# A change to a kernel

A Trainium2 kernel in raw Bass. Each change is traced through the code before it is run; then its result is given, and at the end why.

## The inputs

From the reference program:

~~~python
D_MODEL = 2048
BATCH = 1
SEQ = 256
DEPTH = 1
CHUNK = 64
N_MIXERS = 3
HEAD_DIM = 64
ROPE_THETA = 10000.0
MAX_START_FRAME = 4096
RMS_EPS = 1e-6
SUBLN_EPS = 1e-5
MASK_VALUE = -1e30
SWA_WINDOW = 128
SWA_WINDOW_CHUNKS = SWA_WINDOW // CHUNK
SWA_Q_HEADS = D_MODEL // HEAD_DIM
SWA_KV_HEADS = 8
SWA_GROUP = SWA_Q_HEADS // SWA_KV_HEADS
DIFF_HEADS = D_MODEL // (2 * HEAD_DIM)
DIFF_Q_BLOCK = 128
RWKV_HEAD = 64
RWKV_HEADS = D_MODEL // RWKV_HEAD
RWKV_DECAY_LORA = 96
RWKV_AAA_LORA = 96
RWKV_GATE_LORA = 256
RWKV_LNX_EPS = 64e-5
FFN_HIDDEN = ((8 * D_MODEL // 3 + 255) // 256) * 256
N_SWA_LAYERS = (DEPTH + N_MIXERS - 1) // N_MIXERS
N_DIFF_LAYERS = (DEPTH + N_MIXERS - 2) // N_MIXERS
N_RWKV_LAYERS = DEPTH // N_MIXERS
kernel_name = "hybrid_swa_diff_rwkv7_adaln_sandwich"
~~~

The reference program's inputs, by name, type and shape:

~~~text
x: float32 [1, 256, 2048]
c: float32 [1, 2048]
positions: int32 [1, 256]
mod_w: float32 [1, 2048, 12288]
mod_b: float32 [1, 12288]
norm_g: float32 [1, 4, 2048]
ffn_w_in: float32 [1, 2048, 11264]
ffn_w_out: float32 [1, 5632, 2048]
swa_w_qkv: float32 [1, 2048, 3072]
swa_w_o: float32 [1, 2048, 2048]
swa_sinks: float32 [1, 32]
diff_w_qkv: float32 [0, 2048, 6144]
diff_w_o: float32 [0, 2048, 2048]
diff_lambda: float32 [0, 4, 64]
diff_subln_g: float32 [0, 128]
rwkv_mu: float32 [0, 6, 2048]
rwkv_w_rkv: float32 [0, 3, 2048, 2048]
rwkv_w_o: float32 [0, 2048, 2048]
rwkv_w0: float32 [0, 2048]
rwkv_w1: float32 [0, 2048, 96]
rwkv_w2: float32 [0, 96, 2048]
rwkv_a0: float32 [0, 2048]
rwkv_a1: float32 [0, 2048, 96]
rwkv_a2: float32 [0, 96, 2048]
rwkv_g1: float32 [0, 2048, 256]
rwkv_g2: float32 [0, 256, 2048]
rwkv_k_k: float32 [0, 2048]
rwkv_k_a: float32 [0, 2048]
rwkv_r_k: float32 [0, 32, 64]
rwkv_lnx_g: float32 [0, 2048]
rwkv_lnx_b: float32 [0, 2048]
~~~

## The kernel

This version passes the check below. Parts that the changes do not touch are left out, as marked.

~~~python
from contextlib import ExitStack
import concourse.bass as bass
from concourse import mybir
P = 128
F32 = mybir.dt.float32
F32R = mybir.dt.float32r
I32 = mybir.dt.int32
ACT = mybir.ActivationFunctionType
ALU = mybir.AluOpType
AX = mybir.AxisListType
D = 2048
T = 256
HB = T // P
KT = D // P
N = 512
NB = D // N
HD = 64
HALF = HD // 2
CHUNK = 64
QH = D // HD
# ... lines 21 to 23 left out
FB = F // N
# ... lines 25 to 30 left out
MHALF = D // 2
# ... lines 32 to 38 left out
PI_IN = 3.1415925
TWO_PI = (6.28125, 0.0019350051879882812, 3.0199188e-07)
# ... lines 41 to 47 stand in the diff
        def sem(name):
            return ctx.enter_context(nc.semaphore(name))
# ... lines 50 to 56 left out
        cb = sb("cb", [P, D])
# ... lines 58 to 66 left out
        ones = sb("ones", [P, P])
        gcol = sb("gcol", [P, 4, KT])
        mbias = sb("mbias", [P, 6 * KT])
        modT = sb("modT", [P, 6 * KT])
        acol = sb("acol", [P, KT])
        vcol = sb("vcol", [P, KT])
# ... lines 73 to 86 left out
        def at(name, kb, shape, dt=F32):
            return nc.alloc_sbuf_tensor_at(name, shape, dt, offset=base + int(kb * 1024))
# ... lines 89 to 92 left out
        freq = at("freq", 73.5, [P, HALF])
        ccol = at("ccol", 64, [P, KT])
        ccz = at("ccz", 78, [P, KT, 32])
        gacc = at("gacc", 67, [P, 2, N])
        graw = [at(f"graw{s}", 8 * s, [P, GP * N])[:, :] for s in range(GRING)]
        oThi = at("oThi", 0, [P, KT, T], F32R)
        oTlo = at("oTlo", 16, [P, KT, T], F32R)
        qs = at("qs", 32, [P, HB, N])
        qs0 = at("qs0", 70, [P, HB, N])
        q1a, q1b, q1c = (at(f"q1{e}", kb, [P, HB, N]) for e, kb in (("a", 74), ("b", 32), ("c", 36)))
        qr = at("qr", 36, [P, HB, N])
# ... lines 104 to 109 stand in the diff
        vS = at("vS", 60, [P, KVW])
        pS = at("pS", 62, [P, 2, 2, 4, P])
        pT = at("pT", 70, [P, 2, 2, N])
        whi_g = at("whi_g", 0, [P, WP, N], F32R)
        wlo_g = at("wlo_g", 16, [P, WP, N], F32R)
        whi_in = at("whi_in", 0, [P, 2, WP, N], F32R)
        wlo_in = at("wlo_in", 16, [P, 2, WP, N], F32R)
# ... lines 117 to 123 stand in the diff
        guT = at("guT", 0, [P, FT, T])
        diag3 = at("diag3", 44, [P, 8, P])
        sg = at("sg", 72, [P, HB, N])
        gu = at("gu", 76, [P, HB, N])
        ps = ctx.enter_context(nc.psum_tensor("ps", [P, 8, N], F32))
# ... lines 129 to 131 left out
        w_loaded = [sem(f"w_loaded{s}") for s in range(WRING)]
        hi_done, lo_half, lo_done = sem("hi_done"), sem("lo_half"), sem("lo_done")
        pe_done = sem("pe_done")
        m_loaded = [sem(f"m_loaded{s}") for s in range(MRING)]
        g_loaded = [sem(f"g_loaded{s}") for s in range(GRING)]
        gate_loaded = [sem(f"gate_loaded{s}") for s in range(2)]
        late_loaded = [sem(f"late_loaded{s}") for s in range(4)]
        acc_step = sem("acc_step")
        cz_zero, g_step, g_evac, reduced, mod_added = (
            sem(n) for n in ("cz_zero", "g_step", "g_evac", "reduced", "mod_added"))
        cb_in, g_in, gain_in, cb_pe = sem("cb_in"), sem("g_in"), sem("gain_in"), sem("cb_pe")
        c_in, k_in, x_in, x1_in = sem("c_in"), sem("k_in"), sem("x_in"), sem("x1_in")
        consts = sem("consts")
        id_zero, id_done = sem("id_zero"), sem("id_done")
        silu_c = sem("silu_c")
        setup = sem("setup")
        sines = sem("sines")
        tables = sem("tables")
        xsq, xms, xrs, xn, xt, nT_done = (sem(n) for n in ("xsq", "xms", "xrs", "xn", "xt", "nT_done"))
        a1, hf_done, hhi_done, h_ready = (sem(n) for n in ("a1", "hf_done", "hhi_done", "h_ready"))
        half_done, half_evac = sem("half_done"), sem("half_evac")
        q1_pe, q1_evac, q1_add, q1_sum = sem("q1_pe"), sem("q1_evac"), sem("q1_add"), sem("q1_sum")
        rope_a, rope_b, rope_c = sem("rope_a"), sem("rope_b"), sem("rope_c")
        zeros, v_shift = sem("zeros"), sem("v_shift")
        qk_pe, qT_done, kT_done = sem("qk_pe"), sem("qT_done"), sem("kT_done")
        sc_pe, rmax, m_ready, es_sum, es_done = (
            sem(n) for n in ("sc_pe", "rmax", "m_ready", "es_sum", "es_done"))
        p_exp, den_sum, r_ready, p_act = (
# ... lines 160 to 165 stand in the diff
        hf2, hhi2, h2_ready, a2 = (sem(n) for n in ("hf2", "hhi2", "h2_ready", "a2"))
        nq_done, f3_done, h3_hi, h3_ready = sem("nq_done"), sem("f3_done"), sem("h3_hi"), sem("h3_ready")
        f_half, silu_done, gu_done, gu_pe, guT_done = (
            sem(n) for n in ("f_half", "silu_done", "gu_done", "gu_pe", "guT_done"))
        gk_hi, gk_lo = sem("gk_hi"), sem("gk_lo")
        y2_bank, y2sq, y2sum, y2ms, y2rs, y2_step, y2_gated, y2_diag, y2_pe, y2_act, stored = (
            sem(n) for n in ("y2_bank", "y2sq", "y2sum", "y2ms", "y2rs", "y2_step", "y2_gated", "y2_diag", "y2_pe", "y2_act", "stored"))
# ... lines 173 to 176 left out
        def split_of(q, s):
# ... lines 178 to 180 left out
            if g in (36, 37):
                e = slice(8 * (g - 36), 8 * (g - 35))
                return [t[:, e].rearrange("p (w a) t -> p w (a t)", w=WP) for t in (hThi, hTlo)]
            if g == 40:
                return whi_m, wlo_m
# ... lines 186 to 191 stand in the diff
        @block.sync
        def _(sp):
            def load_w(q, s, src, first=False):
# ... lines 195 to 197 left out
                sp.dma_start(raw[:, s], src).then_inc(w_loaded[s], 16)
            def load_g(n, j):
# ... lines 200 to 202 left out
                sp.dma_start(graw[p % GRING], mod_h[n, j]).then_inc(g_loaded[p % GRING], 16)
            def load_m(n, j):
# ... lines 205 to 207 left out
                src = mod_w[bass.ds(4 * (n - 4 if isinstance(n, int) and n < 8 else n - 8) + f, 1), :,
                            half * MHALF:(half + 1) * MHALF]
                sp.dma_start(mraw[:, j % 4], src.rearrange("a p k -> p (a k)")).then_inc(m_loaded[j % 4], 16)
            def block_src(w, r, col):
                return w[bass.ds(col, 1), r].rearrange("a p t n -> p (a t) n")
            sp.dma_start(ccol[:, :], cT).then_inc(c_in, 16)
            sp.dma_start(cb[0:1, :], crow).then_inc(cb_in, 16)
            def load_first_w(g):
                load_w(g // 4, g % 4, block_src(w_qkv, g // 4, (NB, 0, NB + 1, 1)[g % 4]), first=g < 4)
            def load_block(g):
                if g < 24:
                    src = block_src(w_qkv, g % 4, g // 4 - 2)
                elif g < 40:
                    n, k = WO_ORDER[g - 24]
                    src = block_src(w_o, k, n)
                elif g < 56:
                    c, r = F_FIRST[g - 40]
                    src = block_src(w_in, r, (0, FB, 1, FB + 1)[c])
                else:
                    src = block_src(w_in, g - 56, 2)
# ... lines 228 to 330 left out
            with sp.Fori(0, FT // 4) as i:
                for s in range(4):
                    src = w_out.rearrange("(k s p) (a n) -> s p k a n", p=P, s=4, n=N)[s][:, bass.ds(i, 1)]
# ... lines 334 to 341 left out
        def _(act):
            A = nc.scalar.activation
            def hi(q, s):
# ... lines 345 to 354 left out
                A(split_of(q, s)[0], raw[:, s], ACT.Copy).then_inc(hi_done, 1)
            act.dma_start(mbias[:], modbT).then_inc(g_in, 16)
            for b in range(HB):
                act.dma_start(x0[:, b], x[b * P:(b + 1) * P, :]).then_inc(x_in, 16)
            act.dma_start(gcol[:], gT).then_inc(gain_in, 16)
            for dst, src in ((posi, pos), (freq, invf), (sinkp, sinks)):
                act.dma_start(dst[:], src).then_inc(k_in, 16)
# ... lines 362 to 371 left out
            for b in range(HB):
                act.wait_ge(xrs, b + 1)
# ... lines 374 to 383 stand in the diff
                    A(nT[:, 4 * r:4 * r + 4, b * P:(b + 1) * P],
                      ps[:, X_BANKS[4 * b + r]].rearrange("p (k t) -> p k t", t=P), ACT.Copy).then_inc(nT_done, 1)
            def half_ready(sig, count, q, b):
                if b == 0:
                    act.wait_ge(sig, count)
                else:
                    act.wait_ge(pe_done, 4 * q + 4)
            def q1_part(c, b):
# ... lines 392 to 395 left out
                A((q1a, q1b, q1c)[c][:, b], ps[:, 6 + c % 2], ACT.Copy).then_inc(q1_evac, 1)
            def kqv_out(e, b):
# ... lines 398 to 400 left out
                A((qs, qs0, vr)[e][:, b], ps[:, 2 * e + b], ACT.Copy).then_inc(half_evac, 1)
            sums_out(0)
            hi(0, 0)
            for c in range(4):
                act.wait_ge(hf_done, c + 1)
                A(hThi[:, 4 * c:4 * c + 4], nT[:, 4 * c:4 * c + 4], ACT.Copy).then_inc(hhi_done, 1)
# ... lines 407 to 460 left out
            def evac_q(i, b):
                if b == 0:
                    act.wait_ge(rope_c, i + 1)
                half_ready(half_done, i + 2, 2 + i, b)
                A(qs[:, b], ps[:, b], ACT.Copy).then_inc(half_evac, 1)
# ... lines 466 to 474 left out
            act.wait_ge(half_evac, 6)
# ... lines 476 to 489 left out
            evac_q(2, 0)
            hi_of(20)
# ... lines 492 to 497 stand in the diff
            normalise(1, 0)
            normalise(1, 1)
            hi_of(23)
            pT_out(1)
            qT_out(2)
# ... lines 503 to 508 stand in the diff
            evac_q(3, 1)
            hi_of(25)
            normalise(2, 0)
# ... lines 512 to 523 stand in the diff
                    act.wait_ge(half_evac, 10 + 2 * w + b + 1)
                    if w or b:
# ... lines 526 to 538 left out
            hi_of(30)
# ... lines 540 to 563 stand in the diff
            hi_of(39)
# ... lines 565 to 568 left out
            def squares_x1(b):
                for e in range(4):
                    cs = slice(e * N, (e + 1) * N)
# ... lines 572 to 583 left out
            def h2_hi(n):
# ... lines 585 to 590 left out
                A(hThi[:, 4 * r:4 * r + 4, b * P:(b + 1) * P],
                  hf[:, n % 2].rearrange("p (k t) -> p k t", t=P), ACT.Copy).then_inc(hhi2, 1)
# ... lines 593 to 633 left out
            A(guT[:, 0:4, 0:P], ps[:, 2].rearrange("p (k t) -> p k t", t=P), ACT.Copy).then_inc(guT_done, 1)
            hi(14, 0)
            def f1(i, tail):
                q = 10 + 2 * i
                for u in range(2):
                    for s in range(4):
# ... lines 640 to 642 left out
                        if u == 0 and s == 1:
                            act.wait_ge(gu_pe, 2 * i - 1)
                            A(guT[:, bass.ds(4 * i - 4, 4), 0:P],
                              ps[:, 6].rearrange("p (k t) -> p k t", t=P), ACT.Copy).then_inc(guT_done, 1)
                        if u == 0 and s == 3:
                            act.wait_ge(gu_done, 2 * i)
                            for b in range(HB):
# ... lines 650 to 656 stand in the diff
                    act.wait_ge(guT_done, 2 * (FB - 1))
                A(hThi[:, s], guT[:, bass.ds(4 * i + s, 1)].rearrange("p k t -> p (k t)"),
                  ACT.Copy).then_inc(gk_hi, 1)
# ... lines 660 to 663 left out
            A(guT[:, 4 * FB - 4:4 * FB, 0:P], ps[:, 6].rearrange("p (k t) -> p k t", t=P),
              ACT.Copy).then_inc(guT_done, 1)
# ... lines 666 to 682 left out
                  accum_out=ssq[:, n // NB, n % NB:n % NB + 1]).then_inc(y2sq, 1)
# ... lines 684 to 690 stand in the diff
                A(x1[:, b, 3 * N:], ps[:, b], ACT.Copy).then_inc(y2_act, 1)
# ... lines 692 to 700 left out
        def _(dve):
# ... lines 702 to 720 left out
            count = [0]
# ... lines 722 to 827 left out
            def max_and_sinks(i, x):
# ... lines 829 to 842 left out
                V.tensor_tensor(esink[:, x].rearrange("p u t -> p (u t)"),
                                negm[:, x].rearrange("p u t -> p (u t)"),
                                sinkp[:, 16 * i + 8 * x:16 * i + 8 * x + 8], ALU.add).then_inc(es_sum, 1)
            def denominator(i, u):
                dve.wait_ge(p_exp, 2 * i + u + 1)
                dve.wait_ge(es_done, 2 * i + u + 1)
                V.tensor_tensor(den[:, u], den[:, u], esink[:, u], ALU.add).then_inc(den_sum, 1)
                dve.wait_ge(den_sum, 2 * i + u + 1)
                V.reciprocal(den[:, u], den[:, u]).then_inc(r_ready, 1)
            def oT_lo(i):
                for x in range(2):
                    dve.wait_ge(oThi_done, 2 * i + x + 1)
                    hi4 = oThi[:, 4 * i:4 * i + 4, x * P:(x + 1) * P]
# ... lines 856 to 866 stand in the diff
                next(turned)
# ... lines 868 to 870 left out
            keys = rope_parts(0, half_evac, 2, qs, kr[:])
# ... lines 872 to 874 left out
            first_q = rope_parts(1, half_evac, 4, qs0, qr[:])
# ... lines 876 to 902 left out
            mods(42, 1)
# ... lines 904 to 910 stand in the diff
            mods(46, 1)
# ... lines 912 to 917 left out
            denominator(2, 1)
# ... lines 919 to 928 stand in the diff
            max_and_sinks(3, 1)
# ... lines 930 to 938 left out
            oT_lo(3)
# ... lines 940 to 966 stand in the diff
                V.tensor_scalar(stat[:, 6 + b:7 + b], ssq[:, b, 3:4], 1.0 / D, stat[:, 4 + b:5 + b], ALU.mult,
                                ALU.add).then_inc(yms, 1)
            def residual(b):
                dve.wait_ge(z_done, 3 + b)
                dve.wait_ge(yrs, 2 * b + 1)
                for e in range(4):
                    cs = slice(e * N, (e + 1) * N)
                    V.scalar_tensor_tensor(x1[:, b, cs], y[:, b, cs], rstd[:, b:b + 1], x1[:, b, cs], ALU.mult,
                                           ALU.add).then_inc(x1_done, 1)
# ... lines 976 to 980 left out
                V.tensor_reduce(stat[:, b:b + 1], ssq[:, b], AX.X, ALU.add).then_inc(ychain, 1)
                dve.wait_ge(ychain, 3 + b)
                V.tensor_scalar(stat[:, 8 + b:9 + b], stat[:, b:b + 1], 1.0 / D, RMS_EPS, ALU.mult,
                                ALU.add).then_inc(yms, 1)
            def norm_x1(b):
                dve.wait_ge(yrs, 2 * b + 2)
                for e in range(2 - b):
                    cs = slice(e * D // 2, (e + 1) * D // 2)
                    V.tensor_scalar(y[:, b, cs], x1[:, b, cs], rstd[:, 2 + b:3 + b], None,
                                    ALU.mult).then_inc(n2_dve, 1)
# ... lines 991 to 1011 left out
            dve.wait_ge(half_evac, 14)
            dve.wait_ge(ysq, 4)
            gate(slice(0, 2 * N), 2)
# ... lines 1015 to 1021 stand in the diff
            dve.wait_ge(ychain, 2)
            dve.wait_ge(acc_step, MPN * 10)
            V.scalar_tensor_tensor(acol[:, 0:12], modT[:, 4 * KT:4 * KT + 12], 1.0, gcol[:, 2, 0:12], ALU.add,
                                   ALU.mult).then_inc(a2, 1)
# ... lines 1026 to 1082 left out
            def f1(i, with_mod, tail):
# ... lines 1084 to 1096 left out
                for b in range(HB):
# ... lines 1098 to 1102 left out
                    V.tensor_tensor(gu[:, b], sg[:, b], ps[:, 2 + b], ALU.mult).then_inc(gu_done, 1)
            def gk_low(i, s):
                dve.wait_ge(gk_hi, 4 * i + s + 1)
                V.tensor_tensor(hTlo[:, s], guT[:, bass.ds(4 * i + s, 1)].rearrange("p k t -> p (k t)"),
                                hThi[:, s].bitcast(F32), ALU.subtract).then_inc(gk_lo, 1)
# ... lines 1108 to 1114 stand in the diff
            f1(FB - 1, False, True)
            dve.wait_ge(gu_pe, 2 * FB)
# ... lines 1117 to 1119 left out
            def f2(i, end=False):
                for s in range(4):
# ... lines 1122 to 1124 left out
                    elif not end:
# ... lines 1126 to 1131 left out
            def gated_y2(b, *es):
                for e in es:
                    dve.wait_ge(y2sq, NB * b + e + 1)
                    V.tensor_tensor(gated(b, e), ps[:, NB * b + e], grow[:, e * N:(e + 1) * N],
                                    ALU.mult).then_inc(y2_gated, 1)
            def mean_y2(b):
                dve.wait_ge(y2sq, NB * (b + 1))
                V.tensor_reduce(stat[:, 2 + b:3 + b], ssq[:, b], AX.X, ALU.add).then_inc(y2sum, 1)
                dve.wait_ge(y2sum, b + 1)
                V.tensor_scalar(stat[:, 10 + b:11 + b], stat[:, 2 + b:3 + b], 1.0 / D, RMS_EPS, ALU.mult,
                                ALU.add).then_inc(y2ms, 1)
# ... lines 1143 to 1158 left out
        def _(pool):
# ... lines 1160 to 1170 left out
            def diagonals(dst, rnd):
                G.tensor_tensor(dst[:], ident[:].unsqueeze(1).broadcast_to([P, 8, P]),
                                vcol[:, bass.ds(8 * rnd, 8)].unsqueeze(2).broadcast_to([P, 8, P]),
                                ALU.mult).then_inc(diag_done, 1)
            def load_gate(p):
                if p >= 28:
                    pool.wait_ge(pe_done, p - 4)
                    pool.dma_start(glate[p % 4], mod_h[p // GP, p % GP]).then_inc(late_loaded[p % 4], 16)
# ... lines 1179 to 1184 left out
                pool.dma_start(graw[(1, 3)[p % 2]], mod_h[p // GP, p % GP]).then_inc(gate_loaded[p % 2], 16)
# ... lines 1186 to 1196 left out
            load_gate(27)
            load_gate(28)
# ... lines 1199 to 1208 stand in the diff
                inv_root(rstd[:, dst:dst + 1], stat[:, src:src + 1], yrs)
            rstds(0)
            rstds(1)
# ... lines 1212 to 1220 stand in the diff
            pool.wait_ge(y2ms, 2)
            inv_root(rstd[:, 5:6], stat[:, 11:12], y2rs)
        @block.tensor
        def _(pe):
            mm = nc.tensor.matmul
# ... lines 1226 to 1236 left out
            def project(q, s, hT, lT, bank, half_sig, bank_free=None, slot=None, halves=(0, 1), ends=(0, 3),
                        tiles=range(WP)):
                r = s if slot is None else slot
                for b in halves:
                    if s == ends[0] and bank_free is not None:
                        pe.wait_ge(bank_free[0], bank_free[1] + b)
                    for t in tiles:
# ... lines 1244 to 1246 left out
                        last = three(ps[:, bank + b], hT[:, k, b * P:(b + 1) * P], lT[:, k, b * P:(b + 1) * P],
                                     q, r, t, s == ends[0] and t == 0, s == ends[1] and t == WP - 1)
                    if s == ends[1] and b == 0:
                        last.then_inc(half_sig, 1)
                if 1 in halves and WP - 1 in tiles:
                    last.then_inc(pe_done, 1)
            def turn(dst, src):
                return nc.tensor.transpose(dst, src, ident[:, :])
            def sums(n, js):
                for j in js:
                    p = GP * n + j
                    pe.wait_ge(g_loaded[p % GRING], 16 * (p // GRING + 1))
                    if n >= 2 and j == 0:
                        pe.wait_ge(mod_added, n - 1)
                        pe.wait_ge(q1_evac, 2 * n - 2)
                    for t in range(4):
# ... lines 1263 to 1284 stand in the diff
                    if j == 0:
                        pe.wait_ge(oT_ready, 8)
                for t in range(4):
                    last = mm(ps[32 * t:32 * t + 32, bank], ccz[:, 4 * j + t],
                              src[:, t * N:(t + 1) * N], start=j == 0, stop=j == GP - 1)
                last.then_inc(g_step, 1)
            pe.wait_ge(consts, 1)
            pe.wait_ge(cb_in, 16)
            for e in range(NB):
                mm(ps[:, e], ones[0:1, :], cb[0:1, e * N:(e + 1) * N], start=True, stop=True).then_inc(cb_pe, 1)
# ... lines 1295 to 1298 left out
            for b in range(HB):
                pe.wait_ge(xn, b + 1)
                for r in range(4):
                    if 4 * b + r >= 6:
                        pe.wait_ge(nT_done, 4 * b + r - 5)
                    for t in range(4):
                        last = turn(ps[:, X_BANKS[4 * b + r], t * P:(t + 1) * P], x0[:, b, (4 * r + t) * P:(4 * r + t + 1) * P])
                    last.then_inc(xt, 1)
                sums(0, (2 + b,))
            columns(0)
            def last_q(c, b):
# ... lines 1310 to 1313 left out
                for t in range(WP):
# ... lines 1315 to 1317 left out
                    last = three(ps[:, 6 + (b if c == 3 else c % 2)], hThi[:, k, b * P:(b + 1) * P],
# ... lines 1319 to 1336 left out
            def p_turn(i):
                for x in range(2):
                    for u in range(2):
                        pe.wait_ge(p_act, 4 * i + 2 * x + u + 1)
                        for t in range(4):
                            last = turn(ps[:, 2 + 2 * x + u, t * P:(t + 1) * P], pS[:, x, u, t])
                        last.then_inc(pt_pe, 1)
            def k_turn():
                pe.wait_ge(rope_c, 1)
                pe.wait_ge(half_evac, 4)
                for i in range(4):
                    for b in range(HB):
                        last = turn(ps[:, 2 + i // 2, (2 * (i % 2) + b) * P:(2 * (i % 2) + b + 1) * P],
# ... lines 1350 to 1352 left out
            def q_turn(i):
# ... lines 1354 to 1358 left out
                for pr in range(4):
                    for b in range(HB):
                        last = turn(ps[:, 2 + pr // 2, (2 * (pr % 2) + b) * P:(2 * (pr % 2) + b + 1) * P],
# ... lines 1362 to 1364 left out
            def scores(i):
# ... lines 1366 to 1370 left out
                for x in range(2):
                    for y2 in range(2):
                        c = 2 * x + y2
                        keys = slice(max(c - 1, 0) * CHUNK, (c + 1) * CHUNK)
                        for w in range(2):
                            for u in range(2):
                                rows = slice(u * HD, (u + 1) * HD)
                                t = 2 * y2 + w
                                last = mm(ps[:, 2 + 2 * x + u, t * P:t * P + keys.stop - keys.start],
                                          qT[rows, c, 2 * w:2 * w + 2].rearrange("p m q -> p (m q)"),
                                          kT[rows, i, keys], start=True, stop=True)
                    last.then_inc(sc_pe, 1)
            def outputs(i):
# ... lines 1384 to 1386 left out
                for x in range(2):
                    for y2 in range(2):
                        c = 2 * x + y2
                        for u in range(2):
                            cols = slice((2 * i + u) * HD, (2 * i + u + 1) * HD)
                            o = ps[u * HD:(u + 1) * HD, 4 + x].rearrange("p (m t) -> p m t", m=4)
                            v = (vr[0:CHUNK, 0, cols], vr[:, 0, cols], vS[:, cols], vr[:, 1, cols])[c]
                            rows = slice(0, CHUNK if c == 0 else P)
                            last = mm(o[:, :, y2 * CHUNK:(y2 + 1) * CHUNK], v,
                                      pT[rows, x, u, y2 * 256:(y2 + 1) * 256], start=True, stop=True)
                    last.then_inc(pv_pe, 1)
            def q_block(g, halves=(0, 1)):
                project(g // 4, g % 4, hThi, hTlo, 0, half_done, (half_evac, 1 if g < 20 else 7), halves=halves)
            def o_block(g, halves=(0, 1), ends=(0, 3), tiles=range(WP)):
                n, k = WO_ORDER[g - 24]
# ... lines 1402 to 1408 stand in the diff
            project(3, 3, hThi, hTlo, 4, half_done, slot=2, halves=(0,))
            k_turn()
# ... lines 1411 to 1416 left out
            gate_sums(16)
            q_block(16, (1,))
            q_block(17, (0,))
            gate_sums(17)
            q_block(17, (1,))
            gate_sums(18)
# ... lines 1423 to 1427 left out
            gate_sums(19)
            q_block(19, (0,))
            scores(1)
# ... lines 1431 to 1437 stand in the diff
            p_turn(1)
            gate_sums(22)
# ... lines 1440 to 1442 left out
            gate_sums(23)
            q_block(22, (1,))
# ... lines 1445 to 1451 stand in the diff
            o_block(24, (0,))
            gate_sums(27)
            o_block(24, (1,))
# ... lines 1455 to 1461 stand in the diff
            scores(3)
            o_block(26, (1,))
            o_block(27)
            o_block(28)
            o_block(29, (0,))
            p_turn(3)
# ... lines 1468 to 1492 stand in the diff
            def norm_turn(b, rs):
                for r in rs:
# ... lines 1495 to 1501 left out
                    for t in range(4):
                        k = 4 * r + t
                        last = turn(ps[:, H2_BANKS[n], t * P:(t + 1) * P], y[:, b, k * P:(k + 1) * P])
                    last.then_inc(n2_pe, 1)
# ... lines 1506 to 1512 stand in the diff
            norm_turn(0, (2, 3))
            def gu_turn(i, bank=6):
                for b in range(HB):
                    pe.wait_ge(gu_done, 2 * (i - 1) + b + 1)
                    for t in range(4):
                        last = turn(ps[:, bank + b, t * P:(t + 1) * P], gu[:, b, t * P:(t + 1) * P])
                    last.then_inc(gu_pe, 1)
# ... lines 1520 to 1535 left out
            def f1(i, tail):
# ... lines 1537 to 1539 left out
                    if s == 1:
                        gu_turn(i)
# ... lines 1542 to 1551 stand in the diff
            gu_turn(FB)
            def f2(i, first, end):
# ... lines 1554 to 1556 left out
                def part(s, b):
                    tok = slice(b * P, (b + 1) * P)
                    for n in range(NB):
                        if b == 0 and n % 2 == 0:
                            split_ready(G_F2 // 4 + i, s, n // 2)
                        if first and s == 0 and b == 0 and n == 0:
                            pe.wait_ge(silu_done, 2 * FB)
# ... lines 1564 to 1570 stand in the diff
                                     first and s == 0, end and s == 3)
                        if end and s == 3:
                            last.then_inc(y2_bank, 1)
                    return last
                for s in range(2 if end else 4):
                    hidden_ready(s)
                    for b in range(HB):
                        last = part(s, b)
                    last.then_inc(pe_done, 1)
# ... lines 1580 to 1589 left out
            for b in range(HB):
# ... lines 1591 to 1593 left out
                mm(ps[:, b], ident[:, :], x1[:, b, 3 * N:], start=True, stop=False)
                pe.wait_ge(y2_diag, b + 1)
                pe.wait_ge(y2_gated, NB * (b + 1))
                mm(ps[:, b], diag3[:, b], gated(b, 3), start=False, stop=True).then_inc(y2_pe, 1)
# ... lines 1598 to 1601 left out
PE_FREES = {12: 8, 14: 11, 36: 24, 37: 24, 38: 35, 39: 36, 40: 35, 41: 37, 42: 38, 43: 40, 44: 42, 45: 43}
# ... lines 1603 to 1608 stand in the diff
MOD_DVE, MOD_ACT = (0, 4, 5), (1, 2, 6)
def kernel(**inputs):
    import numpy as np
# ... lines 1612 to 1614 left out
    def cols(a):
        return np.ascontiguousarray(a.reshape(-1, P).T)
    def blocks(w):
        a = np.asarray(w)[0]
# ... lines 1619 to 1623 left out
    invf = (np.float32(1.0) / np.power(np.float32(10000.0), power)).astype(np.float32)
    heads = np.arange(QH).reshape(4, 2, 4).transpose(0, 2, 1).reshape(-1)
    rows = (heads[:, None] * HD + np.arange(HD)).reshape(-1)
    sinks = np.asarray(inputs["swa_sinks"])[0].reshape(4, 2, 2, 2).transpose(3, 0, 1, 2)
    sinks = np.broadcast_to(sinks[:, None, :, None, :, None], (2, CHUNK, 4, 2, 2, 2, 2)).reshape(P, 2 * QH)
    w_qkv = np.array(inputs["swa_w_qkv"])
    w_qkv[..., :D] = w_qkv[..., rows]
    w_o = np.asarray(inputs["swa_w_o"])[:, rows]
    arrays = {
        "x": x,
        "crow": np.ascontiguousarray(np.asarray(inputs["c"]).reshape(1, D)),
        "cT": cols(inputs["c"][0]),
        "mod_h": np.concatenate([np.asarray(inputs["mod_w"])[0][:, a:a + D].reshape(GP, 4, P, 4, N)
                                 .transpose(3, 0, 2, 1, 4).reshape(4, GP, P, 4 * N) for a in (0, 2 * D)]),
        "pos": np.ascontiguousarray(np.asarray(inputs["positions"])[0].reshape(HB, P).T),
        "invf": np.ascontiguousarray(np.broadcast_to(invf, (P, HALF))),
# ... lines 1640 to 1646 stand in the diff
        "w_in": blocks(inputs["ffn_w_in"]),
        "w_out": np.ascontiguousarray(inputs["ffn_w_out"][0]),
# ... lines 1649 to 1654 left out
    args.append(nc.dram_tensor("out_0", (T, D), mb.dt.float32, kind="ExternalOutput").ap())
    build(nc, *args)
    r = run(nc, [feed], core_ids=[0])
    return r.results[0]["out_0"].reshape(1, T, D)
~~~

## The check

Each version is built for the chip and then run in the instruction-level simulator with its race detector on. The run must end, and the outputs must be finite and agree with the reference within bounds. A version can fail by a data race, a semaphore race, a deadlock, NaN or inf, wrong values, a read of memory that it has not written, or a refusal by the build. The simulator fills memory that was never written with NaN and refuses most reads of bytes that still belong to an earlier tile. The race detector takes semaphore waits and drains, with what follows from them, as order. Queue order serves between TensorE's matmuls and transposes, except in the row-tile case below; on another engine it does not order a compute instruction's write after an earlier compute instruction's read, whatever the distance. It also counts as data races, when nothing orders them, two engines on one PSUM bank and 32-partition quadrant, reads included; two matmuls from different row tiles of one tiling mode into one bank and quadrant; and two Pool instructions in which different Q7 cores both read or both write the same 16 partitions, the cores being counted from each operand's start partition. A wait on an engine's compute instruction covers its earlier compute instructions. Most reads of SBUF or PSUM bytes last written under another tensor's name are refused, padding included.

## Change 1, to the kernel above

~~~diff
--- before.py
+++ after.py
@@ -41,7 +41,7 @@
 ROUND = 12582912.0
 def after(q, s, n=1):
     return q + (s + n) // 4, (s + n) % 4
-def build(nc, x, crow, cT, mod_h, pos, invf, mod_w, modbT, gT, w_qkv, w_o, sinks, w_in, w_out, out):
+def build(nc, x, crow, cT, mod_h, pos, invf, mod_w, modbT, gbias, gT, grows, w_qkv, w_o, sinks, w_in, w_out, out):
     with ExitStack() as ctx:
         def sb(name, shape, dt=F32):
             return ctx.enter_context(nc.sbuf_tensor(name, shape, dt))
@@ -104,6 +104,7 @@
         rtmp = at("rtmp", 40, [P, HB, N])
         kr = at("kr", 44, [P, HB, KVW])
         gacc2 = at("gacc2", 44, [P, 2, N])
+        gacc3 = at("gacc3", 42, [P, N])
         qT = at("qT", 48, [P, 4, 4, CHUNK])
         kT = at("kT", 52, [P, 4, T])
         vr = at("vr", 56, [P, HB, KVW])
@@ -117,7 +118,6 @@
         y = at("y", 32, [P, HB, D])
         x1 = at("x1", 48, [P, HB, D])
         grow = at("grow", 64, [P, D])
-        diag1 = at("diag1", 72, [P, 8, P])
         junk = at("junk", 76, [P, N])
         hf = at("hf", 76, [P, 2, 4 * P])
         nq3 = at("nq3", 72, [P, 4, T])
@@ -160,6 +160,8 @@
             sem(n) for n in ("p_exp", "den_sum", "r_ready", "p_act"))
         pt_pe, pt_act = sem("pt_pe"), sem("pt_act")
         pv_pe, oThi_done, oT_ready = sem("pv_pe"), sem("oThi_done"), sem("oT_ready")
+        bias_in = [sem(f"bias_in{s}") for s in range(4)]
+        rows_in, rows_pe, rows_done = sem("rows_in"), sem("rows_pe"), sem("rows_done")
         vc, diag_done, diag_pe, grow_done = sem("vc"), sem("diag_done"), sem("diag_pe"), sem("grow_done")
         ysq, ychain, yms, yrs, z_done = sem("ysq"), sem("ychain"), sem("yms"), sem("yrs"), sem("z_done")
         x1_done, x1sq, n2_act, n2_dve, n2_pe, hf2_act = (sem(n) for n in ("x1_done", "x1sq", "n2_act", "n2_dve", "n2_pe", "hf2_act"))
@@ -186,6 +188,8 @@
             if g in (41, 42, 43):
                 return ((whi[:, 0], wlo[:, 0]), (whi[:, 1], wlo[:, 1]), (whi_in[:, 0], wlo_in[:, 0]))[g - 41]
             return whi[:, s % 2], wlo[:, s % 2]
+        def gate_acc(n):
+            return (gacc2[:, 0], gacc2[:, 1], gacc3[:, :], gacc2[:, 0])[n - 4]
         def piece_of(j):
             return 2 * (j // 4) + j % 2, j // 2 % 2
         block = ctx.enter_context(nc.Block())
@@ -374,10 +378,19 @@
                 A(x0[:, b], x0[:, b], ACT.Copy, scale=rstd[:, b:b + 1]).then_inc(xn, 1)
             def sums_out(n):
                 act.wait_ge(g_step, GP * (n + 1))
+                if n >= 4:
+                    if n == 6:
+                        act.wait_ge(rope_c, 5)
+                    if n == 7:
+                        act.wait_ge(rows_pe, 1)
+                    A(gate_acc(n), ps[:, (6, 7, 6, 5)[n - 4]], ACT.Copy).then_inc(g_evac, 1)
+                    return
                 if n >= 2:
                     act.wait_ge(reduced, n - 1)
-                sums = gacc if n < 4 else gacc2
-                A(sums[:, n % 2], ps[:, 6 + n % 2 if n < 7 else 5], ACT.Copy).then_inc(g_evac, 1)
+                A(gacc[:, n % 2], ps[:, 6 + n % 2], ACT.Copy).then_inc(g_evac, 1)
+            def gate_bias(n):
+                act.wait_ge(g_evac, n + 1)
+                act.dma_start(gate_acc(n)[1:2, :], gbias[n - 4:n - 3, :]).then_inc(bias_in[n - 4], 16)
             for b in range(HB):
                 for r in range(4):
                     act.wait_ge(xt, 4 * b + r + 1)
@@ -492,6 +505,7 @@
             probs(1, 0)
             sums_out(4)
             evac_q(2, 1)
+            gate_bias(4)
             hi_of(21)
             probs(1, 1)
             hi_of(22)
@@ -503,6 +517,7 @@
             oT_out(1)
             sums_out(5)
             hi_of(24)
+            gate_bias(5)
             probs(2, 0)
             evac_q(3, 0)
             probs(2, 1)
@@ -512,12 +527,15 @@
             normalise(2, 1)
             hi_of(26)
             sums_out(6)
+            gate_bias(6)
             def copy_y(w, bank):
                 for b in range(HB):
                     if b == 0:
                         act.wait_ge(half_done, 6 + w)
                     else:
                         act.wait_ge(pe_done, (32, 33, 36)[w])
+                    if w:
+                        act.wait_ge(rows_pe, 2 + w)
                     A(y[:, b, w * N:(w + 1) * N], ps[:, bank + b], ACT.Copy).then_inc(half_evac, 1)
             def square_y(w):
                 for b in range(HB):
@@ -540,24 +558,23 @@
             pT_out(3)
             oT_out(3)
             hi_of(31)
-            def grow_evac(rnd, b0, n0):
+            def grow_evac(rnd, b0):
                 for e in range(2):
-                    act.wait_ge(diag_pe, n0 + 2 * rnd + e + 1)
+                    act.wait_ge(diag_pe, 2 * rnd + e + 1)
                     A(grow[:, bass.ds((2 * rnd + e) * N, N)], ps[:, b0 + e],
                       ACT.Copy).then_inc(grow_done, 1)
+            sums_out(7)
             hi_of(32)
+            gate_bias(7)
             hi_of(33)
-            sums_out(7)
             copy_y(0, 0)
             square_y(0)
             hi_of(34)
             copy_y(1, 6)
-            grow_evac(0, 4, 0)
             hi_of(35)
             act.wait_ge(g_step, 32)
             hi_of(36)
             square_y(1)
-            grow_evac(1, 6, 0)
             hi_of(37)
             hi_of(38)
             copy_y(2, 2)
@@ -650,7 +667,7 @@
                                 half_ready(f_half, 2 * i + 1, q, b)
                                 A(sg[:, b], ps[:, b], ACT.Silu).then_inc(silu_done, 1)
                         if tail and u == 1 and s in (0, 2):
-                            grow_evac(s // 2, 4, 4)
+                            grow_evac(s // 2, 4)
             def gk(i, s):
                 act.wait_ge(pe_done, G_F2 + 4 * i + s - 3)
                 if isinstance(i, int) and i == 0 and s == 0:
@@ -684,7 +701,7 @@
             def scale_diagonal(b):
                 act.wait_ge(y2rs, b + 1)
                 if b == 0:
-                    act.wait_ge(diag_pe, 8)
+                    act.wait_ge(diag_pe, 4)
                 A(diag3[:, b], ident[:, :], ACT.Copy, scale=rstd[:, 4 + b:5 + b]).then_inc(y2_diag, 1)
             def last_column(b):
                 act.wait_ge(y2_pe, b + 1)
@@ -856,11 +873,11 @@
                     V.tensor_tensor(oTlo[:, 4 * i:4 * i + 4, x * P:(x + 1) * P],
                                     ps[:, 4 + x].rearrange("p (a t) -> p a t", t=P), hi4.bitcast(F32),
                                     ALU.subtract).then_inc(oT_ready, 1)
-            def gate_mod(c):
-                bank = (6, 7, 6, 5)[c]
-                cols = slice(2 * KT + 4 * c, 2 * KT + 4 * c + 4)
-                dve.wait_ge(reduced, 5 + c)
-                V.tensor_tensor(modT[:, cols], ps[:, bank, 0:4], mbias[:, cols], ALU.add).then_inc(mod_added, 1)
+            def gate_row(n):
+                cols = slice((n - 4) * N, (n - 3) * N)
+                dve.wait_ge(rows_pe, n - 3)
+                dve.wait_ge(rows_in, 16)
+                V.tensor_tensor(grow[:, cols], ps[:, ROW_BANKS[n - 4]], grow[:, cols], ALU.mult).then_inc(rows_done, 1)
             def rope_q(i):
                 turned = rope_parts(1 + i, half_evac if i > 1 else q1_sum, 2 * (2 + i) if i > 1 else 2, qs, qr[:])
                 next(turned)
@@ -904,7 +921,6 @@
             rope_q(2)
             denominator(1, 1)
             lo_of(22)
-            gate_mod(0)
             mods(43, 3)
             lo_of(23)
             oT_lo(1)
@@ -919,10 +935,8 @@
             lo_of(25)
             rope_q(3)
             mods(51, 2)
-            gate_mod(1)
             lo_of(26)
             mods(53, 2)
-            gate_mod(2)
             oT_lo(2)
             lo_of(27)
             max_and_sinks(3, 0)
@@ -940,27 +954,28 @@
             mods(66, 1)
             lo_of(31)
             mods(67, 2)
+            gate_row(4)
             lo_of(32)
             mods(69, 2)
+            gate_row(5)
             lo_of(33)
             mods(71, 2)
+            gate_row(6)
             lo_of(34)
-            gate_mod(3)
-            dve.wait_ge(oT_ready, 8)
-            dve.wait_ge(mod_added, 8)
-            V.tensor_tensor(vcol[:, :], modT[:, 2 * KT:3 * KT], gcol[:, 1], ALU.mult).then_inc(vc, 1)
+            gate_row(7)
             mods(73, 2)
             lo_of(35)
             mods(75, 2)
             lo_of(36)
             mods(77, 2)
             def gate(cols, count):
-                dve.wait_ge(grow_done, count)
+                dve.wait_ge(rows_done, count)
                 V.tensor_tensor(y[:, :, cols], y[:, :, cols],
                                 grow[:, cols].unsqueeze(1).broadcast_to([P, HB, cols.stop - cols.start]),
                                 ALU.mult).then_inc(z_done, 1)
             def z_last(b):
                 dve.wait_ge(ysq, 7 + b)
+                dve.wait_ge(rows_done, 4)
                 V.tensor_tensor(y[:, b, 3 * N:], ps[:, b], grow[:, 3 * N:], ALU.mult).then_inc(z_done, 1)
             def norm_y(b):
                 dve.wait_ge(ysq, 7 + b)
@@ -1015,7 +1030,7 @@
             lo(9, 2)
             lo(9, 3)
             dve.wait_ge(ysq, 6)
-            gate(slice(2 * N, 3 * N), 4)
+            gate(slice(2 * N, 3 * N), 3)
             V.tensor_reduce(stat[:, 12:14], ssq[:, :, 0:3], AX.X, ALU.add).then_inc(ychain, 1)
             dve.wait_ge(ychain, 1)
             V.tensor_scalar(stat[:, 4:6], stat[:, 12:14], 1.0 / D, RMS_EPS, ALU.mult, ALU.add).then_inc(ychain, 1)
@@ -1108,7 +1123,6 @@
             for i in range(2, 6):
                 f1(i, True, False)
             dve.wait_ge(acc_step, MPN * 16)
-            dve.wait_ge(diag_done, 2)
             V.tensor_tensor(vcol[:, :], modT[:, 5 * KT:6 * KT], gcol[:, 3], ALU.mult).then_inc(vc, 1)
             with dve.Fori(6, FB - 1) as i:
                 f1(i, False, False)
@@ -1199,10 +1213,8 @@
             load_gate(29)
             load_gate(30)
             load_gate(31)
-            pool.wait_ge(vc, 1)
-            diagonals(diag1, 0)
-            pool.wait_ge(diag_pe, 2)
-            diagonals(diag1, 1)
+            pool.wait_ge(pv_pe, 8)
+            pool.dma_start(grow[:, :], grows).then_inc(rows_in, 16)
             def rstds(n):
                 pool.wait_ge(yms, n + 1)
                 dst, src = n % 2 * 2 + n // 2, 6 + n % 2 * 2 + n // 2
@@ -1212,9 +1224,9 @@
             rstds(2)
             rstds(3)
             pool.wait_ge(lo_done, 4 * (10 + 2 * (FB - 1)) + 4)
-            pool.wait_ge(vc, 2)
+            pool.wait_ge(vc, 1)
             diagonals(diag3, 0)
-            pool.wait_ge(diag_pe, 6)
+            pool.wait_ge(diag_pe, 2)
             diagonals(diag3, 1)
             pool.wait_ge(y2ms, 1)
             inv_root(rstd[:, 4:5], stat[:, 10:11], y2rs)
@@ -1263,22 +1275,30 @@
                         last = mm(ps[32 * t:32 * t + 32, 6 + n % 2], ccz[:, 4 * j + t],
                                   graw[p % GRING][:, t * N:(t + 1) * N], start=j == 0, stop=j == GP - 1)
                     last.then_inc(g_step, 1)
-            def columns(n, bank=None):
+            def columns(n):
                 pe.wait_ge(g_evac, n + 1)
-                if bank is None:
-                    bank = 6 + n % 2
-                acc = gacc if n < 4 else gacc2
                 for f in range(4):
-                    last = mm(ps[:, bank, f:f + 1], acc[:, n % 2, f * P:(f + 1) * P], ones[:, 0:1],
+                    last = mm(ps[:, 6 + n % 2, f:f + 1], gacc[:, n % 2, f * P:(f + 1) * P], ones[:, 0:1],
                               start=True, stop=True)
                 last.then_inc(reduced, 1)
+            def gate_rows(n):
+                pe.wait_ge(bias_in[n - 4], 16)
+                if n == 4:
+                    pe.wait_ge(oT_ready, 8)
+                elif n == 6:
+                    pe.wait_ge(g_evac, 8)
+                elif n == 5:
+                    pe.wait_ge(rows_done, 1)
+                else:
+                    pe.wait_ge(rows_done, 2)
+                mm(ps[:, ROW_BANKS[n - 4]], ones[:, :], gate_acc(n), start=True, stop=True).then_inc(rows_pe, 1)
             def gate_sums(p):
                 n, j = p // GP, p % GP
                 if p < 28:
                     src, bank = graw[(1, 3)[p % 2]], 6 + n % 2
                     pe.wait_ge(gate_loaded[p % 2], 16 * ((p - 16) // 2 + 1))
                     if j == 0:
-                        pe.wait_ge(*((q1_sum, n - 3) if n < 6 else (mod_added, 5)))
+                        pe.wait_ge(*((q1_sum, n - 3) if n < 6 else (g_evac, 5)))
                 else:
                     src, bank = glate[p % 4], 5
                     pe.wait_ge(late_loaded[p % 4], 16)
@@ -1402,7 +1422,7 @@
                 pe.wait_ge(oT_ready, 2 * k + 2)
                 bank = (0, 6, 2, 0)[n]
                 if n == 1 and k == 0:
-                    pe.wait_ge(mod_added, 7)
+                    pe.wait_ge(g_evac, 7)
                 free = ((half_evac, 9), None, (pt_act, 13), (half_evac, 11))[n]
                 project(g // 4, k, oThi, oTlo, bank, half_done, free, slot=g % 4, halves=halves, ends=ends,
                         tiles=tiles)
@@ -1431,7 +1451,6 @@
             q_block(19, (1,))
             gate_sums(20)
             q_block(20, (0,))
-            columns(4)
             q_block(20, (1,))
             gate_sums(21)
             q_block(21)
@@ -1445,7 +1464,6 @@
             scores(2)
             gate_sums(24)
             q_block(23, (0,))
-            columns(5)
             gate_sums(25)
             q_block(23, (1,))
             gate_sums(26)
@@ -1455,7 +1473,6 @@
             o_block(25, (0,))
             p_turn(2)
             o_block(25, (1,))
-            columns(6)
             q_turn(3)
             outputs(2)
             o_block(26, (0,))
@@ -1468,25 +1485,23 @@
             o_block(29, (1,))
             outputs(3)
             o_block(30)
-            gate_sums(28)
-            gate_sums(29)
+            for p in range(28, 32):
+                gate_sums(p)
+            gate_rows(4)
             o_block(31)
-            gate_sums(30)
-            gate_sums(31)
-            def spread(src, rnd, bank, n0):
-                pe.wait_ge(diag_done, n0 // 2 + rnd + 1)
+            gate_rows(5)
+            def spread(src, rnd, bank):
+                pe.wait_ge(diag_done, rnd + 1)
                 for e in range(2):
                     for k in range(4):
                         t = mm(ps[:, bank + e, k * P:(k + 1) * P], ones[:, :], src[:, 4 * e + k],
                                start=True, stop=True)
                     t.then_inc(diag_pe, 1)
             o_block(32)
-            columns(7, 5)
+            gate_rows(6)
             o_block(33)
-            spread(diag1, 0, 4, 0)
+            gate_rows(7)
             o_block(34)
-            pe.wait_ge(half_evac, 14)
-            spread(diag1, 1, 6, 0)
             o_block(35)
             for g in (36, 37, 38, 39):
                 o_block(g, (0,))
@@ -1506,7 +1521,7 @@
             for g in (38, 39, 36):
                 o_block(g, (1,), (2, 1))
             o_block(37, (1,), (2, 1), tiles=(0,))
-            pe.wait_ge(grow_done, 4)
+            pe.wait_ge(rows_done, 4)
             pe.wait_ge(half_evac, 16)
             norm_turn(0, (0, 1))
             o_block(37, (1,), (2, 1), tiles=(1, 2, 3))
@@ -1542,10 +1557,10 @@
                 for s in range(4):
                     project(q + 1, s, hThi, hTlo, 2, f_half, (gu_done, 2 * i - 1))
                     if tail and s == 0:
-                        spread(diag3, 0, 4, 4)
+                        spread(diag3, 0, 4)
                     if tail and s == 2:
-                        pe.wait_ge(grow_done, 6)
-                        spread(diag3, 1, 4, 4)
+                        pe.wait_ge(grow_done, 2)
+                        spread(diag3, 1, 4)
             with pe.Fori(2, FB - 1) as i:
                 f1(i, False)
             f1(FB - 1, True)
@@ -1564,7 +1579,7 @@
                         if first and s == 0 and b == 0 and n == 2:
                             pe.wait_ge(gu_done, 2 * FB)
                         if first and s == 0 and b == 1 and n == 0:
-                            pe.wait_ge(grow_done, 8)
+                            pe.wait_ge(grow_done, 4)
                         if first and s == 0 and b == 1 and n == 2:
                             pe.wait_ge(guT_done, 2 * FB)
                         last = three(ps[:, 4 * b + n], hThi[:, s, tok], hTlo[:, s, tok], G_F2 // 4 + i, s, n,
@@ -1603,6 +1618,7 @@
 WO_ORDER = [(0, 0), (0, 1), (1, 0), (1, 1), (0, 2), (1, 2), (2, 0), (0, 3), (1, 3)]
 WO_ORDER += [(2, 1), (2, 2), (2, 3), (3, 0), (3, 1), (3, 2), (3, 3)]
 GATED_ORDER = [(0, 0), (0, 1), (0, 2), (0, 3), (1, 0), (1, 1), (1, 2), (1, 3)]
+ROW_BANKS = (4, 4, 5, 4)
 X_BANKS = (0, 1, 2, 3, 4, 5, 0, 1)
 F_MOD = [(0, 1), (2,), (3,), (4, 5), (6,), (7,), (), ()]
 H2_BANKS = [4, 5, 6, 7, 4, 5, 6, 7]
@@ -1640,7 +1656,9 @@
         "mod_w": np.concatenate([np.asarray(inputs["mod_w"])[0][:, a:b].T.reshape(-1, P, D)
                                  for a, b in ((D, 2 * D), (3 * D, 6 * D))]),
         "modbT": cols(inputs["mod_b"][0]),
+        "gbias": np.ascontiguousarray(np.asarray(inputs["mod_b"])[0][2 * D:3 * D].reshape(4, N)),
         "gT": np.ascontiguousarray(gains),
+        "grows": np.ascontiguousarray(np.broadcast_to(np.asarray(inputs["norm_g"])[0, 1], (P, D))),
         "w_qkv": blocks(w_qkv),
         "w_o": blocks(w_o),
         "sinks": np.ascontiguousarray(sinks),
~~~

### Trace

1. The hunks in order.
- `build` and `arrays` gain `gbias` and `grows`, both in matching positions.
- `gacc3` is new at 42 KiB, 2 KiB long. `diag1` goes.
- `bias_in[0..3]`, `rows_in`, `rows_pe`, `rows_done` and `gate_acc` are new.
- ACT: `sums_out` for n>=4 copies to `gate_acc(n)`. `gate_bias(n)` issues a DMA into partition 1. `copy_y` gains `rows_pe` waits, and the two early `grow_evac` calls go.
- DVE: `gate_row` replaces `gate_mod` and the first `vcol`. `gate` and `z_last` wait on `rows_done`.
- Pool: a DMA of `grows` replaces the `diag1` rounds.
- PE: `gate_rows` replaces `columns(4..7)` and the early `spread`s. The bank waits change to `g_evac` and `rows_done`.
- The counts of `diag_pe`, `grow_done`, `diag_done` and `vc` drop in the tail.

2. Arithmetic. `gate_sums` writes `ps[32*t:32*t+32]`, and the old `columns` summed all 128 partitions with `ones`. The new product `ones[:, :]` by `gate_acc(n)` gives the same sum on every partition. Partition 1 is replaced by the bias row. Is partition 1 zero beforehand? `ccz` is 32 columns wide, with a `cz_zero` semaphore; the line that fills it is left out. With the vector in column 0, rows 1 to 31 of each strip are zero. Nothing printed contradicts that. `gbias[n-4]` is mod_b[2D+(n-4)N ...], matching the second half of `mod_h`, which starts at 2D. The gain is norm_g[0,1], where the old code used `gcol[:, 1]`; the construction of `gains` is left out.

3. Legality. `gate_acc(n)[1:2, :]` is [1,512] and so is `gbias[n-4:n-3, :]`; both are fp32, issued from ACT with no cast. The matmul is fp32 [128,128] by [128,512], exactly one bank. `gate_row` has one PSUM input and one SBUF input, at the same start partition. These are in order.

4. SBUF placement of the accumulators. `gacc2` covers 44 to 48 KiB, `gacc3` 42 to 44. `rtmp` covers 40 to 44, so `gacc3` lies on its second half. Does the n=6 copy overtake rope? `act.wait_ge(rope_c, 5)` precedes it. The ropes are keys and first_q, then `rope_q(1..3)`, five in all, and a wait on DVE's fifth covers its earlier instructions. It closes.
`gacc2[:, 0]` at n=4 lies on `kr`, and the old `reduced` wait is gone. The copy still waits `g_step` 20, raised by `gate_sums(19)`, which PE issues after `k_turn()`. The read of `kr` is covered.
At n=7 `gacc2[:, 0]` is reused: `rows_pe` 1 is `gate_rows(4)`, its last reader.

5. `y` covers 32 to 48. `y[:,1]` starts at 40, so its column blocks w=1, 2 and 3 are 42-44, 44-46 and 46-48. These are `gacc3`, `gacc2[:,0]` and `gacc2[:,1]`.
- `copy_y(1)` waits `rows_pe` 3. PE issues rows 4, 5, 6, 7, so 3 means `gate_rows(6)` has read `gacc3`.
- `copy_y(2)` waits 4, which means `gate_rows(7)` has read `gacc2[:,0]`.
- ACT's `squares_y3` writes block w=3 first, after `copy_y(2)`, whose `rows_pe` 4 also covers `gate_rows(5)`; `z_last` writes it again, behind `rows_done` 4.
- `copy_y(0)` writes 32-34 and 40-42 only.
The bias DMAs finish before the matmul that waits on `bias_in`, so they are covered too.

6. Bias DMA ordering. `gate_bias(n)` waits `g_evac` n+1, so the ACT copy has landed before the DMA is issued. PE waits `bias_in[n-4]` 16, the full increment, with one semaphore per DMA. The Trainium skill (DMA: Bandwidth & Descriptors) says that only the full 16 means all data has landed, and that sharing a semaphore between DMAs in flight is the danger; neither arises. `gate_rows(4)` itself has no wait on `g_evac`, but `bias_in` implies it.

7. `grow` at 64 to 72 lies on `pS` (62-70) and `pT` (70-78). The Pool DMA waits `pv_pe` 8. `outputs(i)` raises it twice for each i, so 8 is the end of `outputs(3)`, after `p_turn(3)` on PE. ACT's writes of `pS` and `pT` feed those PE reads. `gacc` at 67-71 and `qs0` at 70-74 are older than `pS` and `pT`. Is `glate` there? Its definition is left out, but four slots of 8 KiB need 32 KiB, while 64-72 holds only one. `act.wait_ge(g_step, 32)` before `hi_of(36)`, which splits into `hThi`, fits slots in `hThi`/`hTlo`. No conflict is shown. The DMA fills all of `grow` under that name, and `rows_in` 16 precedes the first DVE read.

8. PSUM banks.
- Bank 4: `gate_rows(4)` waits `oT_ready` 8, so ACT and DVE are done with `ps[:,4]` and `ps[:,5]`. `gate_rows(5)` waits `rows_done` 1, after DVE's read for row 4. `gate_rows(7)` waits `rows_done` 2, after row 5.
- Bank 5: `gate_sums(28..31)` wait `oT_ready` 8. `sums_out(7)` reads after `g_step` 32, and `gate_rows(6)` waits `g_evac` 8.
- Bank 6: `gate_sums(24)` waits `g_evac` 5, which is `sums_out(4)`'s read. `o_block(26)`, n=1 and k=0, waits `g_evac` 7, covering bank 6 (n=6) and bank 7 (n=5).
- Later, `norm_turn` on 4 to 7 stands behind `rows_done` 4 and `half_evac` 16. The removed `half_evac` 14 guarded only the removed spread. The o_blocks use 0-3, 6 and 7.
The Trainium skill (PSUM) asks for guarding by bank and quadrant, not by address; every pair above has a semaphore.

9. Cycle hunt over the new waits.
- PE: o_block(30), sums 28..31, rows(4), o_block(31), rows(5), o_block(32), rows(6), o_block(33), rows(7), o_block(34).
- `sums_out(7)` needs `g_step` 32 and `rows_pe` 1, both before o_block(31), whose `hi_of(31)` is already issued.
- `gate_rows(5)` needs `gate_row(4)`, behind `oT_lo(3)`, `lo_of(31)` and `mods(67,2)`; nothing there needs o_block(32). It also needs `rows_in`, and Pool reaches that DMA after `load_gate(31)` (pe_done 27) and `pv_pe` 8.
- `gate_rows(6)` needs `g_evac` 8, which is `sums_out(7)`, before `hi_of(32)`.
- `gate_rows(7)` needs `gate_row(5)`, after `lo_of(32)` and `mods(69,2)`, and `bias_in[3]`, issued after `hi_of(32)`.
- `gate_row(7)` follows `lo_of(34)`. `hi_of(34)` needs at most block 32 finished plus `copy_y(0)`, which waits pe_done 32. Neither needs row 7.
- `copy_y(1)` needs `rows_pe` 3, available after o_block(32).
No cycle appears.

10. Tail counts.
- `vc` now rises once, and Pool waits 1.
- `diag_done` 1 and 2 match `rnd + 1`.
- `diag_pe` ends at 4: `grow_evac` waits 1..4, Pool 2, `scale_diagonal` 4.
- `grow_done` ends at 4: PE waits 2, then 4.
- `mod_added` keeps its four early increments; the printed waits on 5, 7 and 8 are all gone. The remaining `reduced` waits concern n<4.
- The removed `dve.wait_ge(diag_done, 2)` protected `vcol` from Pool's earlier read, which no longer exists.

11. `gate(slice(0, 2N), 2)` reads rows 4 and 5, `gate(2N..3N, 3)` row 6, `z_last` row 7. Each has a `rows_done` wait, so the same-engine DVE read-after-write is ordered. `ROW_BANKS` is a module global, set before `build` is called.

12. Weighing. No fault survives. The riskiest new access is the copy into `gacc3` over `rtmp` and its later overwrite by `y`; `rope_c` 5 and the `rows_pe` 3 in `copy_y` close it. What remains is the unseen column of `ccz`, the row of `gains`, and any unprinted wait on an old count. The forecast is a pass.

Verdict before the run: it passes the check (chance of passing: 87 in 100).

### Result

The version passed the check. It also gave the right result on a Trainium2 chip.

## Why change 1 passed

A near version failed with a data race:

~~~text
RaceCondition: Single-core race (core 0)
WRITE(pT_84) without proper synchronization with prior op WRITE(gacc3_78) that updates bias_in to 48, but this WRITE only waited on bias_in >= 0. The prior op is SDMA packets on HWDGE queue of Activation (qActDynamicHW) engines 0 (#11 on engine 0).
Prior Instruction I-1176 : ACT DMACopy wait:S[g_evac]>=7 out=[dt.float32@gacc3_78_set+512:[[512, 1], [1, 512]]] in=[dt.float32@in_gbias_set+1024:[[512, 1], [1, 512]]] queue=qActDynamicHW mode=Copy oob_is_err=True cce_op=AluOpType.bypass single_packet=False ant_dge_precooked=True  update:S[bias_in]+=16
[cut]
~~~

From that version to this one:

~~~diff
--- before.py
+++ after.py
@@ -105,5 +105,5 @@
         kr = at("kr", 44, [P, HB, KVW])
         gacc2 = at("gacc2", 44, [P, 2, N])
-        gacc3 = at("gacc3", 74, [P, N])
+        gacc3 = at("gacc3", 42, [P, N])
         qT = at("qT", 48, [P, 4, 4, CHUNK])
         kT = at("kT", 52, [P, 4, T])
@@ -161,5 +161,6 @@
         pt_pe, pt_act = sem("pt_pe"), sem("pt_act")
         pv_pe, oThi_done, oT_ready = sem("pv_pe"), sem("oThi_done"), sem("oT_ready")
-        bias_in, rows_in, rows_pe, rows_done = sem("bias_in"), sem("rows_in"), sem("rows_pe"), sem("rows_done")
+        bias_in = [sem(f"bias_in{s}") for s in range(4)]
+        rows_in, rows_pe, rows_done = sem("rows_in"), sem("rows_pe"), sem("rows_done")
         vc, diag_done, diag_pe, grow_done = sem("vc"), sem("diag_done"), sem("diag_pe"), sem("grow_done")
         ysq, ychain, yms, yrs, z_done = sem("ysq"), sem("ychain"), sem("yms"), sem("yrs"), sem("z_done")
@@ -379,4 +380,6 @@
                 act.wait_ge(g_step, GP * (n + 1))
                 if n >= 4:
+                    if n == 6:
+                        act.wait_ge(rope_c, 5)
                     if n == 7:
                         act.wait_ge(rows_pe, 1)
@@ -388,5 +391,5 @@
             def gate_bias(n):
                 act.wait_ge(g_evac, n + 1)
-                act.dma_start(gate_acc(n)[1:2, :], gbias[n - 4:n - 3, :]).then_inc(bias_in, 16)
+                act.dma_start(gate_acc(n)[1:2, :], gbias[n - 4:n - 3, :]).then_inc(bias_in[n - 4], 16)
             for b in range(HB):
                 for r in range(4):
@@ -532,4 +535,6 @@
                     else:
                         act.wait_ge(pe_done, (32, 33, 36)[w])
+                    if w:
+                        act.wait_ge(rows_pe, 2 + w)
                     A(y[:, b, w * N:(w + 1) * N], ps[:, bank + b], ACT.Copy).then_inc(half_evac, 1)
             def square_y(w):
@@ -1278,5 +1283,5 @@
                 last.then_inc(reduced, 1)
             def gate_rows(n):
-                pe.wait_ge(bias_in, 16 * (n - 3))
+                pe.wait_ge(bias_in[n - 4], 16)
                 if n == 4:
                     pe.wait_ge(oT_ready, 8)
~~~

The accumulators borrow SBUF that other tensors also use, so the easiest break is a write that overlaps a live `gate_acc(n)`. The code decides the case: bytes shared between two engines need a semaphore path from last use to next write.

`gacc3` at 42 KiB lies on the upper half of `rtmp` and on `y[:, 1, N:2*N]`. `act.wait_ge(rope_c, 5)` holds the n=6 copy behind the last rope. In `copy_y(1, 6)`, `act.wait_ge(rows_pe, 2 + w)` asks for 3, so `gate_rows(6)` has read the tile.

The near version put `gacc3` at 74 KiB, inside `pT` (70 to 78 KiB). Its message names I-1176, the n=6 bias DMA: `g_evac` >= 7, source offset 1024, `bias_in` to 48. A later write of `pT` waited on `bias_in` >= 0. The message does not say which call made that write. It is likely from `pT_out(2)`, whose line is left out: it follows `p_turn(2)`, which PE issues after `gate_sums(27)` and `o_block(24, (1,))`, and on ACT it can only stand after `normalise(2, 1)`, so after `sums_out(6)` and `gate_bias(6)`. `pT_out(3)` writes the same bytes again before `sums_out(7)`, while PE reads `gacc3` only after `o_block(32)`. The sums would be overwritten too, so those bytes were wrong for any schedule.

That version also had one `bias_in` for four DMAs. The Trainium skill, DMA: Bandwidth & Descriptors, says increments from a later DMA can fill an earlier count. The cut message does not report that; whether it would have been reported is not run. `bias_in[n - 4]` at 16 removes it.

The trace in hindsight. The forecast was right. Steps 4 and 5 decided it: `rtmp` at 40 to 44 is released by `rope_c` 5, and the `y[:, 1]` blocks at 42, 44 and 46 KiB are held by `rows_pe` 3 for the first and `rows_pe` 4 for the other two. Step 6 found the one semaphore per DMA. 

Step 2 rested on the unseen fill of `ccz` and on `gains`, and step 7 guessed where `glate` lies. The right result in the simulator and on the chip settles the values doubted in step 2; for `glate` the race detector found no conflict.

To carry over. When a small accumulator is placed inside another tensor's bytes, list every tensor on those bytes between its first write and its last read, and find a wait at both ends, including for a DMA that patches part of it. Give each DMA that can be in flight its own semaphore where a wait asks for less than the total of their increments.
